# A change to a kernel

A Trainium2 kernel in Tile. Each change is traced through the code before it is run; then its result is given, and at the end why.

## The inputs

From the reference program:

~~~python
D_MODEL = 1024
BATCH = 1
SEQ = 512
DEPTH = 2
D_BRANCH = 512
D_MIX = 3 * D_BRANCH
A_HEADS = 4
A_QK_DIM = 64
A_V_DIM = 2 * A_QK_DIM
A_QK_COLS = A_HEADS * 2 * A_QK_DIM
A_V_COLS = A_HEADS * A_V_DIM
B_HEADS = 4
B_QK_DIM = 64
B_V_DIM = 128
B_QK_COLS = B_HEADS * B_QK_DIM
B_V_COLS = B_HEADS * B_V_DIM
RET_CHUNK = 128
ROPE_BASE = 10000.0
C_GROUPS = 4
C_GROUP_DIM = D_BRANCH // C_GROUPS
POOL_WINDOWS = (2, 4, 8, 16)
NUM_BUCKETS = 32
MAX_DISTANCE = 128
Q_BLOCK = 128
EPS = 1e-6
COLUMN_SIZES = (A_QK_COLS, A_QK_COLS, A_V_COLS, D_BRANCH,
                B_QK_COLS, B_QK_COLS, B_V_COLS, D_BRANCH,
                D_BRANCH, D_BRANCH)
D_IN = 2 * A_QK_COLS + A_V_COLS + 2 * B_QK_COLS + B_V_COLS + 4 * D_BRANCH
kernel_name = "hybrid_diffattn_retention_pool_encoder"
_drawn_inputs = setup_inputs
def setup_inputs(seed: int = 0) -> dict:
    key = jax.random.key(seed)
    ks = jax.random.split(key, 11)
    x = jax.random.normal(ks[0], (BATCH, SEQ, D_MODEL), jnp.float32)
    norm_w = 1.0 + 0.05 * jax.random.normal(ks[1], (DEPTH, D_MODEL), jnp.float32)
    w_in = jax.random.normal(ks[2], (DEPTH, D_MODEL, D_IN), jnp.float32) * D_MODEL ** -0.5
    diff_lambda = 0.1 * jax.random.normal(ks[3], (DEPTH, 4, A_QK_DIM), jnp.float32)
    diff_subln_w = 1.0 + 0.05 * jax.random.normal(ks[4], (DEPTH, A_V_DIM), jnp.float32)
    e = jnp.stack([5.0 + jnp.arange(B_HEADS, dtype=jnp.float32),
                   5.5 + jnp.arange(B_HEADS, dtype=jnp.float32)])
    ret_decay_logit = (jnp.log(jnp.power(2.0, e) - 1.0)[None]
                       + 0.05 * jax.random.normal(ks[5], (DEPTH, 2, B_HEADS), jnp.float32))
    pool_w = jax.random.normal(ks[6], (DEPTH, C_GROUPS, C_GROUP_DIM, C_GROUP_DIM), jnp.float32) * C_GROUP_DIM ** -0.5
    pool_scale = 0.5 + 0.1 * jax.random.normal(ks[7], (DEPTH, D_BRANCH), jnp.float32)
    w_out = jax.random.normal(ks[8], (DEPTH, D_MIX, D_MODEL), jnp.float32) * D_MIX ** -0.5
    rel_bias = 0.1 * jax.random.normal(ks[9], (NUM_BUCKETS, A_HEADS), jnp.float32)
    final_norm_w = 1.0 + 0.05 * jax.random.normal(ks[10], (D_MODEL,), jnp.float32)
    return {'x': x, 'norm_w': norm_w, 'w_in': w_in, 'diff_lambda': diff_lambda,
            'diff_subln_w': diff_subln_w, 'ret_decay_logit': ret_decay_logit,
            'pool_w': pool_w, 'pool_scale': pool_scale, 'w_out': w_out,
            'rel_bias': rel_bias, 'final_norm_w': final_norm_w}
def setup_inputs(seed=0):
    import zlib
    import numpy as np
    out = dict(_drawn_inputs(seed))
    spreads = {}
    factors = {'diff_lambda': 4.214, 'diff_subln_w': 3.336}
    for name, (base, spread) in spreads.items():
        noise = np.random.default_rng([zlib.crc32(name.encode()), seed]).standard_normal(out[name].shape)
        drawn = base * np.exp(spread * noise) if base else spread * noise
        out[name] = __import__('jax').numpy.asarray(drawn.astype(out[name].dtype))
    for name, factor in factors.items():
        out[name] = (out[name] * factor).astype(out[name].dtype)
    return out
~~~

## The kernel

This version passes the check below.

~~~python
import math
from contextlib import ExitStack
import numpy as np
import concourse.bass as bass
import concourse.tile as tile
from concourse import mybir
from concourse._compat import with_exitstack
from concourse.masks import make_identity
F32 = mybir.dt.float32
F32R = mybir.dt.float32r
AF = mybir.ActivationFunctionType
ALU = mybir.AluOpType
AX = mybir.AxisListType
P = 128
S = 512
D = 1024
KD = D // P
NT = S // P
DEPTH = 2
EPS = 1e-6
WINDOWS = (2, 4, 8, 16)
AQ, AK, AV, AG, BQ, BK, BV, BG, CU, CG = 0, 512, 1024, 1536, 2048, 2304, 2560, 3072, 3584, 4096
WBUFS = 5
PADL = 8
UW = PADL + S + 8
ORDER = "bv bqk0 bqk1 bg0 B0 cu0 cg0 bg1 B1 Cy0 cu1 cg1 bg2 B2 Cy1 cu2 cg2 bg3 B3 Cy2 cu3 cg3 qk0 av ag0 qk1 ag1 A0 Cy3 oC0 oC1 Am0 qk2 ag2 A1 Am1 qk3 ag3 A2 Am2 A3 oB0 oB1 oP0 oP1 Am3 oQ0 oQ1".split()
HIGH = {"A": 400, "Am": 400, "B": 0}
@with_exitstack
def trunk(ctx: ExitStack, tc: tile.TileContext, ins: dict, out: bass.AP):
    nc = tc.nc
    x_d = ins["x"][0]
    w_in, w_out = ins["w_in"], ins["w_out"]
    pool = ctx.enter_context(tc.tile_pool(name="sb", bufs=1))
    psum = ctx.enter_context(tc.tile_pool(name="ps", bufs=1, space=bass.MemoryType.PSUM))
    dram = ctx.enter_context(tc.tile_pool(name="dr", bufs=1, space=bass.MemoryType.DRAM))
    def sb(tag, shape, bufs=1, dt=F32, name=None):
        return pool.tile(list(shape), dt, tag=tag, bufs=bufs, name=name or tag)
    def bank(tag, bufs):
        return psum.tile([P, S], F32, tag=tag, bufs=bufs, name=tag)
    def pj():
        return bank("pj", 3)
    def lgp():
        return bank("lg", 2)
    def tpp():
        return bank("tp", 2)
    def ovp():
        return bank("ov", 1)
    def soft():
        return sb("soft", [P, S], 4)
    def ttile(shape=(P, 1024), dt=F32):
        return sb("T", shape, 4, dt)
    def mixed(tag):
        return sb(tag, [P, 2, S], 4, F32R)
    xt = [sb(f"x{t}", [P, D]) for t in range(NT)]
    def load_bcast(row):
        t = sb("wbc", [P, D])
        nc.sync.dma_start(t, row.partition_broadcast(P))
        return t
    nc.sync.dma_start(xt[0], x_d[0:P, :])
    nw = load_bcast(ins["norm_w"][0])
    ident = sb("ident", [P, P])
    make_identity(nc, ident)
    neghalf = sb("neghalf", [P, 4])
    nc.vector.memset(neghalf, -0.5)
    def g_cols(l, c):
        return [w_in[l, :, c:c + P].rearrange("(k p) c -> p k c", p=P)]
    def g_tok(l, c):
        return [w_in[l, g * 256:(g + 1) * 256, c:c + 512].rearrange("(k p) c -> p k c", p=P) for g in range(4)]
    def g_out(l, e0, half):
        return [w_out[l, e0 + g * 256:e0 + (g + 1) * 256, half * 512:(half + 1) * 512]
                .rearrange("(k p) c -> p k c", p=P) for g in range(2)]
    def unit_granules(l, u):
        if u in ("bv", "av"):
            return g_tok(l, BV if u == "bv" else AV)
        kind, i = u[:-1], int(u[-1])
        if kind in ("bg", "ag", "cu", "cg"):
            return g_cols(l, {"bg": BG, "ag": AG, "cu": CU, "cg": CG}[kind] + i * P)
        if kind == "bqk":
            return g_cols(l, BQ + i * P) + g_cols(l, BK + i * P)
        if kind == "qk":
            return g_cols(l, AQ + i * P) + g_cols(l, AK + i * P)
        if kind in ("oA", "oB", "oC"):
            return g_out(l, {"oA": 0, "oB": 512, "oC": 1024}[kind], i)
        if kind in ("oP", "oQ"):
            return g_out(l, 0, i)[0 if kind == "oP" else 1:][:1]
        return []
    granules = [g for l in range(DEPTH) for u in ORDER for g in unit_granules(l, u)]
    wt = []
    wstate = [0]
    def emit_granule():
        src = granules[len(wt)]
        shp = [P, src.shape[1], src.shape[2]]
        raw = sb("wraw", shp, 2)
        nc.sync.dma_start(raw, src)
        hi = sb("wh", shp, WBUFS, F32R)
        nc.scalar.copy(hi, raw)
        lo = sb("wl", shp, WBUFS, F32R)
        nc.vector.tensor_tensor(lo, raw, hi.bitcast(F32), op=ALU.subtract)
        wt.append((hi, lo))
    def take(n):
        i = wstate[0]
        wstate[0] += n
        while len(wt) < min(i + WBUFS, len(granules)):
            emit_granule()
        return wt[i:i + n]
    DUP = nc.gpsimd
    def split(dh, dl, src):
        nc.scalar.copy(dh, src)
        nc.vector.tensor_tensor(dl, src, dh.bitcast(F32), op=ALU.subtract)
    def rms_rows(t, wb, dst):
        st = sb("st", [P, 2], 4)
        nc.scalar.activation(dst, xt[t], AF.Square, accum_out=st[:, 0:1])
        nc.vector.tensor_scalar(st[:, 0:1], st[:, 0:1], 1.0 / D, EPS, op0=ALU.mult, op1=ALU.add)
        nc.gpsimd.tensor_tensor(st[:, 1:2], st[:, 0:1], neghalf[:, 0:1], op=ALU.pow)
        nc.vector.scalar_tensor_tensor(dst, xt[t], st[:, 1:2], wb, op0=ALU.mult, op1=ALU.mult)
    def transpose4(src, step=None):
        tp = tpp()
        for j in range(4):
            blk = src[:, j::4] if step else src[:, j * P:(j + 1) * P]
            nc.tensor.transpose(tp[:, j * P:(j + 1) * P], blk, ident)
        return tp.rearrange("p (j c) -> p j c", j=4)
    def norm_tile(t, wb, hh, hl):
        xs = ttile()
        rms_rows(t, wb, xs)
        for b in range(2):
            tv = transpose4(xs[:, b * 512:(b + 1) * 512])
            split(hh[:, b * 4:b * 4 + 4, t * P:(t + 1) * P], hl[:, b * 4:b * 4 + 4, t * P:(t + 1) * P], tv)
    def mm3(ps, lh, ll, rh, rl, first, last):
        nc.tensor.matmul(ps, lh, rh, start=first, stop=False)
        nc.tensor.matmul(ps, lh, rl, start=False, stop=False)
        nc.tensor.matmul(ps, ll, rh, start=False, stop=last)
    def mm_stacked(ps, qk, m, cols):
        nc.tensor.matmul(ps, qk[:, m, cols], qk[:, 2 + 2 * m, :], start=True, stop=False)
        nc.tensor.matmul(ps, qk[:, m, cols], qk[:, 3 + 2 * m, :], start=False, stop=True)
    def proj_tok(ps, gs, hh, hl, t):
        for k in range(KD):
            wh, wl = gs[k // 2]
            mm3(ps, hh[:, k, t * P:(t + 1) * P], hl[:, k, t * P:(t + 1) * P],
                wh[:, k % 2, :], wl[:, k % 2, :], k == 0, k == KD - 1)
    def proj_T(hh, hl):
        (wh, wl), = take(1)
        ps = pj()
        for k in range(KD):
            mm3(ps, wh[:, k, :], wl[:, k, :], hh[:, k, :], hl[:, k, :], k == 0, k == KD - 1)
        return ps
    def gate(hh, hl):
        ps = proj_T(hh, hl)
        g = sb("gate", [P, S], 2)
        nc.scalar.activation(g, ps, AF.Tanh, scale=0.5)
        nc.vector.scalar_tensor_tensor(g, g, 1.0, ps, op0=ALU.add, op1=ALU.mult)
        return g
    def stack_halves(dst, slots, src, scale, dup):
        for m in range(2):
            a, b = slice(64 * m, 64 * m + 64), slice(64 - 64 * m, P - 64 * m)
            s0 = slots + (2 * m if dup else m)
            hi = dst[a, s0, :]
            lo = dst[a, s0 + 1, :] if dup else dst[b, s0, :]
            if scale is None:
                split(hi, lo, src[a, :])
            else:
                nc.scalar.activation(hi, src[a, :], AF.Copy, scale=scale)
                nc.vector.scalar_tensor_tensor(lo, src[a, :], scale, hi.bitcast(F32), op0=ALU.mult, op1=ALU.subtract)
            if dup:
                DUP.tensor_copy(dst[b, s0:s0 + 2, :], dst[a, s0:s0 + 2, :].bitcast(F32))
    def headnorm(ov, scale, g):
        o = sb("hn", [P, S], 1)
        nc.scalar.copy(o, ov)
        og = sb("og", [P, S], 1)
        nc.vector.scalar_tensor_tensor(og, ov, scale, g, op0=ALU.mult, op1=ALU.mult)
        tv = transpose4(o, step=4)
        st = sb("st4", [P, 8], 2)
        for j in range(4):
            nc.scalar.activation(o[:, j * P:(j + 1) * P], tv[:, j, :], AF.Square, accum_out=st[:, j:j + 1])
        nc.vector.tensor_scalar(st[:, 0:4], st[:, 0:4], 1.0 / P, EPS, op0=ALU.mult, op1=ALU.add)
        nc.gpsimd.tensor_tensor(st[:, 4:8], st[:, 0:4], neghalf, op=ALU.pow)
        row = dram.tile([S], F32, tag="row", bufs=4, name="row")
        nc.sync.dma_start(row.rearrange("(p j) -> p j", j=4), st[:, 4:8])
        rb = o
        nc.sync.dma_start(rb, row.partition_broadcast(P))
        nc.vector.tensor_tensor(og, og, rb, op=ALU.mult)
        return og
    def out_half(ms, half, after=None):
        ne = len(ms)
        gs = take(ne // 2)
        for t in range(NT):
            ps = pj()
            for e in range(ne):
                wh, wl = gs[e // 2]
                mm3(ps, ms[e][:, 0, t * P:(t + 1) * P], ms[e][:, 1, t * P:(t + 1) * P],
                    wh[:, e % 2, :], wl[:, e % 2, :], e == 0, e == ne - 1)
            xs = xt[t][:, half * 512:(half + 1) * 512]
            nc.vector.tensor_tensor(xs, xs, ps, op=ALU.add)
            if after is not None:
                after(t)
    lam_t = [sb(f"lam{l}", [P, 1]) for l in range(DEPTH)]
    cols = sb("cols", [P, 10])
    gdram = dram.tile([4, 1024], F32, tag="gd", name="gd")
    ddram = dram.tile([8, 1024], F32, tag="dd", name="dd")
    edge = sb("edge", [P, 26])
    cosT = sb("cos", [P, S])
    sinT = sb("sin", [P, S])
    def small_tables():
        for q in range(4):
            nc.sync.dma_start(cosT[32 * q:32 * q + 32, :], ins["c_cos"])
            nc.sync.dma_start(sinT[32 * q:32 * q + 32, :], ins["c_sin"][q % 2])
        dec = sb("dec", [8, 16])
        z = dec[:, 0:2]
        for l in range(DEPTH):
            for d in range(2):
                nc.sync.dma_start(dec[4 * l:4 * l + 4, d:d + 1], ins["ret_decay_logit"][l, d].unsqueeze(1))
        az = dec[:, 2:4]
        nc.vector.tensor_scalar(az, z, -1.0, None, op0=ALU.mult)
        nc.vector.tensor_tensor(az, az, z, op=ALU.max)
        y = dec[:, 4:6]
        nc.scalar.activation(y, az, AF.Exp, scale=-1.0)
        s = dec[:, 6:8]
        nc.vector.tensor_scalar(s, y, 2.0, None, op0=ALU.add)
        nc.vector.reciprocal(s, s)
        nc.vector.tensor_tensor(s, s, y, op=ALU.mult)
        s2 = dec[:, 8:10]
        nc.vector.tensor_tensor(s2, s, s, op=ALU.mult)
        acc = dec[:, 10:12]
        nc.vector.memset(acc, 1.0 / 21.0)
        for k in range(9, -1, -1):
            nc.vector.tensor_tensor(acc, acc, s2, op=ALU.mult)
            nc.vector.tensor_scalar(acc, acc, 1.0 / (2 * k + 1), None, op0=ALU.add)
        nc.vector.tensor_tensor(acc, acc, s, op=ALU.mult)
        lg = dec[:, 12:14]
        nc.vector.tensor_scalar(lg, z, 0.0, None, op0=ALU.min)
        nc.vector.scalar_tensor_tensor(lg, acc, -2.0, lg, op0=ALU.mult, op1=ALU.add)
        nb = dec[:, 14:15]
        nc.vector.tensor_scalar(nb, lg[:, 1:2], -1.0, None, op0=ALU.mult)
        dist = ttile()
        nc.sync.dma_start(dist[0:8, :], ins["c_dist"].partition_broadcast(8))
        arg = ttile()
        nc.vector.tensor_scalar(arg[0:8, :], dist[0:8, :], lg[:, 0:1], None, op0=ALU.mult)
        nc.vector.scalar_tensor_tensor(arg[0:8, :], dist[0:8, :], nb, arg[0:8, :], op0=ALU.mult, op1=ALU.min)
        nc.scalar.activation(arg[0:8, :], arg[0:8, :], AF.Exp)
        nc.sync.dma_start(ddram, arg[0:8, :])
        rows = soft()
        nc.sync.dma_start(rows[0:2, 0:P], ins["diff_subln_w"])
        nc.sync.dma_start(rows[2:10, 0:P], ins["pool_scale"].rearrange("l (g c) -> (l g) c", c=P))
        tp = tpp()
        nc.tensor.transpose(tp[:, 0:10], rows[0:10, 0:P], ident[0:10, 0:10])
        for l in range(DEPTH):
            lam_init = 0.8 - 0.6 * math.exp(-0.3 * l)
            nc.vector.tensor_scalar(cols[:, l:l + 1], tp[:, l:l + 1], 0.5 * (1.0 - lam_init), None, op0=ALU.mult)
        nc.vector.tensor_scalar(cols[:, 2:10], tp[:, 2:10], 0.5, None, op0=ALU.mult)
        nc.sync.dma_start(edge, ins["c_edge"].partition_broadcast(P))
        oh = ttile()
        nc.sync.dma_start(oh[0:32, :], ins["c_onehot"])
        rb = sb("rb", [32, 4])
        nc.sync.dma_start(rb, ins["rel_bias"])
        gsb = ttile()
        for i in range(2):
            ps = lgp()
            nc.tensor.matmul(ps[0:4, :], rb, oh[0:32, i * 512:(i + 1) * 512], start=True, stop=True)
            nc.vector.tensor_copy(gsb[0:4, i * 512:(i + 1) * 512], ps[0:4, :])
        nc.sync.dma_start(gdram, gsb[0:4, :])
        dl = soft()
        nc.sync.dma_start(dl, ins["diff_lambda"].rearrange("l a d -> (l a d)").partition_broadcast(P))
        dv = dl.rearrange("p (l a b d) -> p l a b d", l=2, a=2, b=2)
        pr = soft()[:, 0:256].rearrange("p (l a d) -> p l a d", l=2, a=2)
        nc.vector.tensor_tensor(pr, dv[:, :, :, 0, :], dv[:, :, :, 1, :], op=ALU.mult)
        ls = sb("ls", [P, 4])
        nc.vector.tensor_reduce(ls, pr.rearrange("p l a d -> p (l a) d"), axis=AX.X, op=ALU.add)
        nc.scalar.activation(ls, ls, AF.Exp)
        for l in range(DEPTH):
            lam_init = 0.8 - 0.6 * math.exp(-0.3 * l)
            nc.vector.tensor_tensor(lam_t[l], ls[:, 2 * l:2 * l + 1], ls[:, 2 * l + 1:2 * l + 2], op=ALU.subtract)
            nc.vector.tensor_scalar(lam_t[l], lam_t[l], lam_init, None, op0=ALU.add)
    def toeplitz(src, row):
        t = sb("wide", [P, 896], 1)
        nc.sync.dma_start(t, bass.AP(src.tensor, src[row:row + 1, :].offset, [[1, P], [1, 896]]))
        return t
    def toep_tile(t, i):
        return t[:, i * P:i * P + S][:, ::-1]
    class Layer:
        def __init__(self, l):
            self.l = l
            self.hh, self.hl = sb("hh", [P, KD, S], 1, F32R), sb("hl", [P, KD, S], 1, F32R)
            self.gates, self.qk, self.og = {}, {}, {}
            self.mix = {"A": {}, "B": {}, "C": {}}
        def norm(self, t, wb):
            norm_tile(t, wb, self.hh, self.hl)
        def values(self):
            self.vh, self.vl = sb("vh", [P, NT, 512], 1, F32R), sb("vl", [P, NT, 512], 1, F32R)
            gs = take(4)
            for t in range(NT):
                ps = pj()
                proj_tok(ps, gs, self.hh, self.hl, t)
                split(self.vh[:, t, :], self.vl[:, t, :], ps)
        def to_mixed(self, branch, h, og):
            m = mixed("mB" if branch == "B" else "mAC")
            split(m[:, 0, :], m[:, 1, :], og)
            self.mix[branch][h] = m
        def gate(self, key):
            self.gates[key] = gate(self.hh, self.hl)
        def rotated(self):
            ps = proj_T(self.hh, self.hl)
            sw = soft()
            for q in range(4):
                a, b = 32 * q, 32 * (q ^ 1)
                nc.scalar.copy(sw[a:a + 32, :], ps[b:b + 32, :])
            r = soft()
            nc.vector.tensor_tensor(r, ps, cosT, op=ALU.mult)
            nc.vector.tensor_tensor(sw, sw, sinT, op=ALU.mult)
            nc.vector.tensor_tensor(r, r, sw, op=ALU.add)
            return r
        def b_qk(self, pr):
            t = sb("qk", [P, 6, S], 2, F32R)
            stack_halves(t, 0, self.rotated(), None, False)
            stack_halves(t, 2, self.rotated(), None, True)
            self.qk["B", pr] = t
        def b_head(self, h):
            dt_ = toeplitz(ddram, 4 * self.l + h)
            qk = self.qk["B", h // 2]
            ov = ovp()
            for m in range(NT):
                lg = lgp()
                ms = slice(m * P, (m + 1) * P)
                s0 = 2 + 2 * (h % 2)
                nc.tensor.matmul(lg, qk[:, s0, ms], qk[:, h % 2, :], start=True, stop=False)
                nc.tensor.matmul(lg, qk[:, s0 + 1, ms], qk[:, h % 2, :], start=False, stop=True)
                s = soft()
                nc.vector.scalar_tensor_tensor(s, lg, 0.125, toep_tile(dt_, m), op0=ALU.mult, op1=ALU.mult)
                it = ttile([P, 2, S], F32R)
                split(it[:, 0, :], it[:, 1, :], s)
                mm3(ov, self.vh[:, m, h * P:(h + 1) * P], self.vl[:, m, h * P:(h + 1) * P],
                    it[:, 0, :], it[:, 1, :], m == 0, m == NT - 1)
            self.to_mixed("B", h, headnorm(ov, 0.5, self.gates["bg", h]))
        def a_qk(self, h):
            t = sb("qk", [P, 6, S], 2, F32R)
            stack_halves(t, 0, proj_T(self.hh, self.hl), 0.125, False)
            stack_halves(t, 2, proj_T(self.hh, self.hl), None, True)
            self.qk["A", h] = t
        def a_head(self, h):
            qk = self.qk["A", h]
            bt = toeplitz(gdram, h)
            ov = ovp()
            for half in range(2):
                ah, al = ttile([P, NT, 256], F32R), ttile([P, NT, 256], F32R)
                for i2 in range(2):
                    i = half * 2 + i2
                    st = sb("sm", [P, 8], 4)
                    e = []
                    for mp in range(2):
                        lg = lgp()
                        mm_stacked(lg, qk, mp, slice(i * P, (i + 1) * P))
                        s = soft()
                        nc.vector.tensor_tensor_reduce(s, lg, toep_tile(bt, i), scale=1.0, scalar=-3e38,
                                                       op0=ALU.add, op1=ALU.max, accum_out=st[:, mp:mp + 1])
                        nc.vector.tensor_scalar(st[:, 2 + mp:3 + mp], st[:, mp:mp + 1], -1.0, None, op0=ALU.mult)
                        nc.scalar.activation(s, s, AF.Exp, bias=st[:, 2 + mp:3 + mp], accum_out=st[:, 4 + mp:5 + mp])
                        e.append(s)
                    nc.vector.reciprocal(st[:, 6:8], st[:, 4:6])
                    nc.vector.tensor_tensor(st[:, 7:8], st[:, 7:8], lam_t[self.l], op=ALU.mult)
                    nc.scalar.activation(e[1], e[1], AF.Copy, scale=st[:, 7:8])
                    nc.vector.scalar_tensor_tensor(e[0], e[0], st[:, 6:7], e[1], op0=ALU.mult, op1=ALU.subtract)
                    tv = transpose4(e[0])
                    split(ah[:, :, i2 * P:(i2 + 1) * P], al[:, :, i2 * P:(i2 + 1) * P], tv)
                for kt in range(NT):
                    mm3(ov[:, half * 256:(half + 1) * 256], self.vh[:, kt, h * P:(h + 1) * P],
                        self.vl[:, kt, h * P:(h + 1) * P], ah[:, kt, :], al[:, kt, :], kt == 0, kt == NT - 1)
            self.og[h] = headnorm(ov, cols[:, self.l:self.l + 1], self.gates["ag", h])
        def c_pool(self, gi):
            if gi == 0:
                pw = sb("wraw", [P, 8, P], 2)[:, 0:4, :]
                nc.sync.dma_start(pw, ins["pool_w"][self.l].rearrange("g c d -> c g d"))
                self.pwh, self.pwl = sb("pwh", [P, 4, P], 1, F32R), sb("pwl", [P, 4, P], 1, F32R)
                split(self.pwh, self.pwl, pw)
            w = WINDOWS[gi]
            hw = w // 2
            ps = proj_T(self.hh, self.hl)
            u = sb("u", [P, UW], 1)
            nc.gpsimd.memset(u[:, 0:PADL], 0.0)
            nc.gpsimd.memset(u[:, PADL + S:UW], 0.0)
            nc.scalar.copy(u[:, PADL:PADL + S], ps)
            c = sb("uc", [P, UW], 1)
            n, step, cur = UW, 1, u
            while step < w:
                n -= step
                nc.vector.tensor_tensor(c[:, 0:n], cur[:, 0:n], cur[:, step:step + n], op=ALU.add)
                cur = c
                step *= 2
            ws = c[:, PADL - hw:PADL - hw + S]
            nc.vector.tensor_tensor(ws[:, 0:hw], ws[:, 0:hw], edge[:, 2 * hw - 2 - gi:3 * hw - 2 - gi], op=ALU.mult)
            if hw > 1:
                nc.vector.tensor_tensor(ws[:, S - hw + 1:S], ws[:, S - hw + 1:S], edge[:, 3 * hw - 2 - gi:4 * hw - 3 - gi], op=ALU.mult)
            nc.vector.scalar_tensor_tensor(ws, ws, 1.0 / w, u[:, PADL:PADL + S], op0=ALU.mult, op1=ALU.subtract)
            m = mixed("mAC")
            split(m[:, 0, :], m[:, 1, :], ws)
            self.mix["C"][gi] = m
        def c_mix(self, gi):
            m = self.mix["C"][gi]
            y = pj()
            mm3(y, self.pwh[:, gi, :], self.pwl[:, gi, :], m[:, 0, :], m[:, 1, :], True, True)
            cc = 2 + 4 * self.l + gi
            g = self.gates["cg", gi]
            nc.vector.scalar_tensor_tensor(g, y, cols[:, cc:cc + 1], g, op0=ALU.mult, op1=ALU.mult)
            split(m[:, 0, :], m[:, 1, :], g)
        def run(self, u, after):
            if u in ("bv", "av"):
                self.values()
                return
            kind, i = u[:-1], int(u[-1])
            if kind in ("bg", "ag", "cg"):
                self.gate((kind, i))
            elif kind == "bqk":
                self.b_qk(i)
            elif kind == "B":
                self.b_head(i)
            elif kind == "qk":
                self.a_qk(i)
            elif kind == "A":
                self.a_head(i)
            elif kind == "Am":
                self.to_mixed("A", i, self.og[i])
            elif kind == "cu":
                self.c_pool(i)
            elif kind == "Cy":
                self.c_mix(i)
            else:
                br, es = {"oP": ("A", (0, 1)), "oQ": ("A", (2, 3))}.get(kind, (kind[1], range(4)))
                out_half([self.mix[br][e] for e in es], i, after)
    lay = Layer(0)
    for t in range(NT):
        if t > 0:
            nc.sync.dma_start(xt[t], x_d[t * P:(t + 1) * P, :])
        lay.norm(t, nw)
        emit_granule()
    for l in range(DEPTH):
        nxt = None
        for n, u in enumerate(ORDER):
            if l == 0 and n == 1:
                small_tables()
            if u == ORDER[-1]:
                if l + 1 < DEPTH:
                    nw = load_bcast(ins["norm_w"][l + 1])
                    nxt = Layer(l + 1)
                    def after(t):
                        nxt.norm(t, nw)
                else:
                    fw = load_bcast(ins["final_norm_w"])
                    def after(t):
                        y = ttile()
                        rms_rows(t, fw, y)
                        nc.sync.dma_start(out[0, t * P:(t + 1) * P, :], y)
            if u[:-1] in HIGH:
                with tc.high_priority(HIGH[u[:-1]]):
                    lay.run(u, None)
            else:
                lay.run(u, after if u == ORDER[-1] else None)
        lay = nxt
def _constants():
    lin = np.linspace(0.0, 1.0, 32, dtype=np.float32)
    theta = np.float32(1.0) / (10000.0 ** lin.astype(np.float64)).astype(np.float32)
    ang = (theta[:, None] * np.arange(S, dtype=np.float32)[None, :]).astype(np.float64)
    cos = np.cos(ang).astype(np.float32)
    sin = np.sin(ang).astype(np.float32)
    rel = 511 - np.arange(1024)
    dist = rel.astype(np.float32)
    onehot = np.zeros((32, 1024), np.float32)
    for j, r in enumerate(rel):
        n = abs(int(r))
        b = n
        if n >= 8:
            b = 8
            while b < 15 and n * n >= 64 * 2 ** (b - 7):
                b += 1
        onehot[b + (16 if r > 0 else 0), j] = 1.0
    edge = np.ones(26, np.float32)
    for gi, w in enumerate(WINDOWS):
        hw = w // 2
        o = 2 * hw - 2 - gi
        for p in range(hw):
            edge[o + p] = w / (p + hw)
        for i, p in enumerate(range(S - hw + 1, S)):
            edge[o + hw + i] = w / (S - (p - hw))
    return {
        "c_cos": cos,
        "c_sin": np.stack([-sin, sin]),
        "c_dist": dist,
        "c_onehot": onehot,
        "c_edge": edge,
    }
_INS = ["x", "norm_w", "w_in", "diff_lambda", "diff_subln_w", "ret_decay_logit", "pool_w", "pool_scale", "w_out",
        "rel_bias", "final_norm_w"]
def kernel(**inputs):
    import concourse.bacc as bacc
    from concourse.bass_utils import run_bass_kernel_spmd
    nc = bacc.Bacc("TRN2", target_bir_lowering=False, num_devices=1, dynamic_dma_scratch_size=1024)
    arrays, aps = {}, {}
    values = {n: np.ascontiguousarray(inputs[n]) for n in _INS}
    values.update(_constants())
    for name, a in values.items():
        arrays[f"in_{name}"] = a
        aps[name] = nc.dram_tensor(f"in_{name}", a.shape, mybir.dt.from_np(a.dtype), kind="ExternalInput").ap()
    o = nc.dram_tensor("out_0", (1, S, D), F32, kind="ExternalOutput").ap()
    with tile.TileContext(nc, schedule_with_timeline_sim=True) as tc:
        trunk(tc, aps, o)
    r = run_bass_kernel_spmd(nc, [arrays], core_ids=[0])
    return r.results[0]["out_0"]
~~~

## The check

Each version is built for the chip and then run in the instruction-level simulator with its race detector on. The run must end, and the outputs must be finite and agree with the reference within bounds. A version can fail by a data race, a semaphore race, a deadlock, NaN or inf, wrong values, a read of memory that it has not written, or a refusal by the build. The simulator fills memory that was never written with NaN and refuses most reads of bytes that still belong to an earlier tile. Tile gives a tile its slot at its first write; tiles of one tag take their slots in the order in which the code first writes them, while other ready work may be reordered; a deadlock over slots is found when the kernel is built.

## Change 1, to the kernel above

~~~diff
--- before.py
+++ after.py
@@ -5,7 +5,6 @@
 import concourse.tile as tile
 from concourse import mybir
 from concourse._compat import with_exitstack
-from concourse.masks import make_identity
 F32 = mybir.dt.float32
 F32R = mybir.dt.float32r
 AF = mybir.ActivationFunctionType
@@ -24,19 +23,247 @@
 PADL = 8
 UW = PADL + S + 8
 ORDER = "bv bqk0 bqk1 bg0 B0 cu0 cg0 bg1 B1 Cy0 cu1 cg1 bg2 B2 Cy1 cu2 cg2 bg3 B3 Cy2 cu3 cg3 qk0 av ag0 qk1 ag1 A0 Cy3 oC0 oC1 Am0 qk2 ag2 A1 Am1 qk3 ag3 A2 Am2 A3 oB0 oB1 oP0 oP1 Am3 oQ0 oQ1".split()
-HIGH = {"A": 400, "Am": 400, "B": 0}
+HIGH = {"A": 2000, "Am": 2000, "B": 300}
+def _axes(text):
+    out, group = [], None
+    for w in text.replace("(", " ( ").replace(")", " ) ").split():
+        if w == "(":
+            group = []
+        elif w == ")":
+            out.append(group)
+            group = None
+        elif group is not None:
+            group.append(w)
+        else:
+            out.append([w])
+    return out
+class View:
+    def __init__(self, base, p0, p1, idx, steps):
+        self.base, self.p0, self.p1, self.idx, self.steps = base, p0, p1, idx, steps
+    def __getitem__(self, key):
+        key = key if isinstance(key, tuple) else (key,)
+        a, b, _ = key[0].indices(self.p1 - self.p0)
+        return View(self.base, self.p0 + a, self.p0 + b, self.idx[key[1:]], self.steps + (("get", key),))
+    def bitcast(self, dt):
+        return View(self.base, self.p0, self.p1, self.idx, self.steps + (("bitcast", dt),))
+    def rearrange(self, pattern, **sizes):
+        if self.base.space == "dram":
+            return View(self.base, self.p0, self.p1, self.idx, self.steps + (("rearrange", pattern, sizes),))
+        lhs, rhs = (_axes(t) for t in pattern.split("->"))
+        dims = {}
+        for group, n in zip(lhs[1:], self.idx.shape):
+            known = 1
+            for g in group:
+                known *= sizes.get(g, 1)
+            for g in group:
+                dims[g] = sizes.get(g, n // known)
+        flat = [g for group in lhs[1:] for g in group]
+        want = [g for group in rhs[1:] for g in group]
+        idx = self.idx.reshape([dims[g] for g in flat]).transpose([flat.index(g) for g in want])
+        idx = idx.reshape([math.prod(dims[g] for g in group) for group in rhs[1:]])
+        return View(self.base, self.p0, self.p1, idx, self.steps + (("rearrange", pattern, sizes),))
+    def partition_broadcast(self, n):
+        return View(self.base, self.p0, self.p1, self.idx, self.steps + (("pbroadcast", n),))
+    def toeplitz(self, row):
+        return View(self.base, self.p0, self.p1, self.idx, self.steps + (("toeplitz", row),))
+    def mask(self):
+        if self.base.space == "dram":
+            return 1
+        m = np.zeros(self.base.free, np.uint8)
+        m[self.idx.reshape(-1)] = 1
+        return int.from_bytes(np.packbits(m).tobytes(), "big")
+    def resolve(self):
+        t = self.base.real
+        for step in self.steps:
+            if step[0] == "get":
+                t = t[step[1]]
+            elif step[0] == "bitcast":
+                t = t.bitcast(step[1])
+            elif step[0] == "rearrange":
+                t = t.rearrange(step[1], **step[2])
+            elif step[0] == "pbroadcast":
+                t = t.partition_broadcast(step[1])
+            else:
+                t = bass.AP(t.tensor, t[step[1]:step[1] + 1, :].offset, [[1, P], [1, 896]])
+        return t
+class Base:
+    def __init__(self, space, tag, shape, bufs, dt):
+        self.space, self.tag, self.shape, self.bufs, self.dt = space, tag, list(shape), bufs, dt
+        self.free = math.prod(shape[1:])
+        self.writes, self.reads, self.left, self.slot, self.real, self.last = [], [], 0, None, None, 0
+class Op:
+    __slots__ = ("engine", "method", "args", "kw", "deps", "users", "bases", "prio", "need", "ready", "end", "time",
+                 "kind", "hold", "unit", "nb", "start")
+LATENCY = {("PE", "PE"): 0, ("DVE", "DVE"): 60, ("ACT", "ACT"): 60, ("POOL", "POOL"): 60, ("SP", "SP"): 0}
+class Recorder:
+    def __init__(self):
+        self.ops, self.boost, self.unit = [], 0, ""
+        for name, engine in (("tensor", "PE"), ("vector", "DVE"), ("scalar", "ACT"), ("gpsimd", "POOL"), ("sync", "SP")):
+            setattr(self, name, _Engine(self, name, engine))
+    def tile(self, space, tag, shape, bufs, dt):
+        b = Base(space, tag, shape, bufs, dt)
+        return View(b, 0, shape[0], np.arange(b.free).reshape(shape[1:]), ())
+    def add(self, name, engine, method, args, kw):
+        op = Op()
+        op.engine, op.method, op.args, op.kw = engine, (name, method), args, kw
+        op.prio, op.unit = len(self.ops) - self.boost, self.unit
+        outs = [args[0]] + ([kw["accum_out"]] if "accum_out" in kw else [])
+        ins = [v for v in list(args[1:]) + [x for k, x in kw.items() if k != "accum_out"] if isinstance(v, View)]
+        deps, bases = {}, []
+        for views, write in ((ins, False), (outs, True)):
+            for v in views:
+                if not isinstance(v, View):
+                    continue
+                b, m = v.base, v.mask()
+                if b not in bases:
+                    bases.append(b)
+                def hits(entries):
+                    return [e for e in entries if e[1] < v.p1 and v.p0 < e[2] and e[3] & m]
+                for e in hits(b.writes) + (hits(b.reads) if write else []):
+                    if e[0] is not op:
+                        deps[id(e[0])] = e[0]
+                entry = (op, v.p0, v.p1, m)
+                if write:
+                    def covered(e):
+                        return v.p0 <= e[1] and e[2] <= v.p1 and not e[3] & ~m and e[0] is not op
+                    b.writes = [e for e in b.writes if not covered(e)] + [entry]
+                    b.reads = [e for e in b.reads if not covered(e)]
+                else:
+                    b.reads.append(entry)
+        for b in bases:
+            b.left += 1
+        op.bases, op.deps, op.users = bases, list(deps.values()), []
+        op.time, op.hold = cost(engine, method, args, kw)
+        self.ops.append(op)
+    def schedule(self):
+        for op in self.ops:
+            op.need, op.ready, op.end = len(op.deps), 0, None
+            for d in op.deps:
+                d.users.append(op)
+        fifo, slots = {}, {}
+        first = set()
+        for op in self.ops:
+            op.nb = 0
+            for b in op.bases:
+                if id(b) not in first:
+                    first.add(id(b))
+                    fifo.setdefault(b.tag, []).append((b, op))
+                    slots.setdefault(b.tag, [(0, i) for i in range(b.bufs)])
+                    op.nb += 1
+        heads = {t: 0 for t in fifo}
+        free = {e: 0 for e in ("PE", "DVE", "ACT", "POOL", "SP")}
+        pools = {e: [] for e in free}
+        bus, order = 0, []
+        def enable(op):
+            if op.need == 0 and op.nb == 0:
+                pools[op.engine].append(op)
+        def grant(tag):
+            q = fifo[tag]
+            while heads[tag] < len(q) and slots[tag]:
+                b, op = q[heads[tag]]
+                slots[tag].sort()
+                t, i = slots[tag].pop(0)
+                b.slot = i
+                heads[tag] += 1
+                op.ready = max(op.ready, t)
+                op.nb -= 1
+                enable(op)
+        for op in self.ops:
+            if op.need == 0 and op.nb == 0:
+                pools[op.engine].append(op)
+        for tag in fifo:
+            grant(tag)
+        while len(order) < len(self.ops):
+            best = None
+            for e, pl in pools.items():
+                if pl:
+                    t = max(free[e], min(op.ready for op in pl))
+                    if best is None or t < best[0]:
+                        best = (t, e)
+            assert best is not None, "the order of the units leaves every engine waiting"
+            t, e = best
+            pl = pools[e]
+            op = min((o for o in pl if o.ready <= t + SLACK[e]), key=lambda o: o.prio)
+            pl.remove(op)
+            start = max(t, op.ready)
+            op.start = start
+            free[e] = start + op.hold
+            if e == "SP":
+                bus = max(bus, start + 1500) + op.time
+                op.end = bus + 900
+            else:
+                op.end = start + op.time
+            order.append(op)
+            for b in op.bases:
+                b.left -= 1
+                b.last = max(b.last, op.end + 60)
+                if b.left == 0:
+                    slots[b.tag].append((b.last, b.slot))
+                    grant(b.tag)
+            for u in op.users:
+                u.need -= 1
+                u.ready = max(u.ready, op.end + LATENCY.get((op.engine, u.engine), 250 if "PE" in (op.engine, u.engine) else 130))
+                enable(u)
+        self.span = max(op.end for op in order)
+        return order
+class _Engine:
+    def __init__(self, rec, name, engine):
+        self._rec, self._name, self._engine = rec, name, engine
+    def __getattr__(self, method):
+        return lambda *args, **kw: self._rec.add(self._name, self._engine, method, args, kw)
+SLACK = {"PE": 40, "DVE": 40, "ACT": 40, "POOL": 0, "SP": 0}
+def cost(engine, method, args, kw):
+    out = args[0]
+    n = out.idx.size if isinstance(out, View) else 0
+    psum = any(isinstance(a, View) and a.base.space == "psum" for a in args)
+    if engine == "PE":
+        if method == "transpose":
+            return 109, 109
+        f32 = args[1].base.dt == F32 and not any(s[0] == "bitcast" for s in args[1].steps)
+        if f32:
+            return 2 * 110 + 4 * n * 0.417, 2 * 110 + 4 * n * 0.417
+        t = max(107, n * 0.417) + 2.5
+        return t, t
+    if engine == "SP":
+        nbytes = (out.p1 - out.p0) * n * 4 if isinstance(out, View) and out.base.space != "dram" else P * D * 4
+        if isinstance(out, View) and out.base.space == "dram":
+            nbytes = 16384
+        return nbytes / 360.0, 460
+    if engine == "DVE":
+        if method == "tensor_tensor":
+            t = 1.041 * n + 69
+        elif method == "scalar_tensor_tensor":
+            t = 1.041 * n + 127
+        elif method == "tensor_scalar":
+            t = (1.17 if psum else 0.64) * n + 69
+        elif method == "tensor_copy":
+            t = (1.04 if psum else 0.521) * n + 68
+        elif method == "reciprocal":
+            t = 6.2 * n + 69
+        else:
+            t = 1.041 * max(n, 2) + 75
+        return t, t
+    if engine == "ACT":
+        t = 0.833 * n + (52 if psum else 94)
+        for k in ("bias", "scale"):
+            t += 93 * isinstance(kw.get(k), View)
+        t += 93 * ("accum_out" in kw)
+        return t, t
+    if method == "tensor_tensor":
+        return 300 + 164 * n, 300 + 164 * n
+    return 60 + 1.3 * n, 60 + 1.3 * n
 @with_exitstack
 def trunk(ctx: ExitStack, tc: tile.TileContext, ins: dict, out: bass.AP):
-    nc = tc.nc
+    nc = Recorder()
     x_d = ins["x"][0]
     w_in, w_out = ins["w_in"], ins["w_out"]
     pool = ctx.enter_context(tc.tile_pool(name="sb", bufs=1))
     psum = ctx.enter_context(tc.tile_pool(name="ps", bufs=1, space=bass.MemoryType.PSUM))
     dram = ctx.enter_context(tc.tile_pool(name="dr", bufs=1, space=bass.MemoryType.DRAM))
     def sb(tag, shape, bufs=1, dt=F32, name=None):
-        return pool.tile(list(shape), dt, tag=tag, bufs=bufs, name=name or tag)
+        return nc.tile("sb", tag, shape, bufs, dt)
     def bank(tag, bufs):
-        return psum.tile([P, S], F32, tag=tag, bufs=bufs, name=tag)
+        return nc.tile("psum", tag, [P, S], bufs, F32)
     def pj():
         return bank("pj", 3)
     def lgp():
@@ -59,7 +286,7 @@
     nc.sync.dma_start(xt[0], x_d[0:P, :])
     nw = load_bcast(ins["norm_w"][0])
     ident = sb("ident", [P, P])
-    make_identity(nc, ident)
+    nc.sync.dma_start(ident, ins["c_ident"])
     neghalf = sb("neghalf", [P, 4])
     nc.vector.memset(neghalf, -0.5)
     def g_cols(l, c):
@@ -103,7 +330,7 @@
         while len(wt) < min(i + WBUFS, len(granules)):
             emit_granule()
         return wt[i:i + n]
-    DUP = nc.gpsimd
+    DUP = nc.vector
     def split(dh, dl, src):
         nc.scalar.copy(dh, src)
         nc.vector.tensor_tensor(dl, src, dh.bitcast(F32), op=ALU.subtract)
@@ -173,7 +400,7 @@
             nc.scalar.activation(o[:, j * P:(j + 1) * P], tv[:, j, :], AF.Square, accum_out=st[:, j:j + 1])
         nc.vector.tensor_scalar(st[:, 0:4], st[:, 0:4], 1.0 / P, EPS, op0=ALU.mult, op1=ALU.add)
         nc.gpsimd.tensor_tensor(st[:, 4:8], st[:, 0:4], neghalf, op=ALU.pow)
-        row = dram.tile([S], F32, tag="row", bufs=4, name="row")
+        row = nc.tile("dram", "row", [S], 4, F32)
         nc.sync.dma_start(row.rearrange("(p j) -> p j", j=4), st[:, 4:8])
         rb = o
         nc.sync.dma_start(rb, row.partition_broadcast(P))
@@ -194,8 +421,8 @@
                 after(t)
     lam_t = [sb(f"lam{l}", [P, 1]) for l in range(DEPTH)]
     cols = sb("cols", [P, 10])
-    gdram = dram.tile([4, 1024], F32, tag="gd", name="gd")
-    ddram = dram.tile([8, 1024], F32, tag="dd", name="dd")
+    gdram = nc.tile("dram", "gd", [4, 1024], 1, F32)
+    ddram = nc.tile("dram", "dd", [8, 1024], 1, F32)
     edge = sb("edge", [P, 26])
     cosT = sb("cos", [P, S])
     sinT = sb("sin", [P, S])
@@ -271,7 +498,7 @@
             nc.vector.tensor_scalar(lam_t[l], lam_t[l], lam_init, None, op0=ALU.add)
     def toeplitz(src, row):
         t = sb("wide", [P, 896], 1)
-        nc.sync.dma_start(t, bass.AP(src.tensor, src[row:row + 1, :].offset, [[1, P], [1, 896]]))
+        nc.sync.dma_start(t, src.toeplitz(row))
         return t
     def toep_tile(t, i):
         return t[:, i * P:i * P + S][:, ::-1]
@@ -446,12 +673,21 @@
                         y = ttile()
                         rms_rows(t, fw, y)
                         nc.sync.dma_start(out[0, t * P:(t + 1) * P, :], y)
-            if u[:-1] in HIGH:
-                with tc.high_priority(HIGH[u[:-1]]):
-                    lay.run(u, None)
-            else:
-                lay.run(u, after if u == ORDER[-1] else None)
+            nc.boost, nc.unit = HIGH.get(u[:-1], 0), u
+            lay.run(u, after if u == ORDER[-1] else None)
+            nc.boost = 0
         lay = nxt
+    pools = {"sb": pool, "psum": psum, "dram": dram}
+    with tc.manual_schedule():
+        for op in nc.schedule():
+            for b in op.bases:
+                if b.real is None:
+                    name = f"{b.tag}_{b.slot}"
+                    b.real = pools[b.space].tile(b.shape, b.dt, tag=name, bufs=1, name=name)
+            def real(v):
+                return v.resolve() if isinstance(v, View) else v
+            name, method = op.method
+            getattr(getattr(tc.nc, name), method)(*[real(a) for a in op.args], **{k: real(v) for k, v in op.kw.items()})
 def _constants():
     lin = np.linspace(0.0, 1.0, 32, dtype=np.float32)
     theta = np.float32(1.0) / (10000.0 ** lin.astype(np.float64)).astype(np.float32)
@@ -478,6 +714,7 @@
         for i, p in enumerate(range(S - hw + 1, S)):
             edge[o + hw + i] = w / (S - (p - hw))
     return {
+        "c_ident": np.eye(P, dtype=np.float32),
         "c_cos": cos,
         "c_sin": np.stack([-sin, sin]),
         "c_dist": dist,
~~~

### Trace

1. The diff, in order.
 - `make_identity` import dropped.
 - `HIGH` becomes A 2000, Am 2000, B 300.
 - New `View`, `Base`, `Op`, `Recorder`, `_Engine`, `cost`: every instruction is recorded, given dependences by partition range and element mask, list-scheduled, then replayed.
 - `nc = Recorder()`; `sb`, `bank`, `row`, `gdram`, `ddram` become recorded tiles.
 - `ident` is loaded by DMA from new `c_ident`.
 - `DUP` moves from `nc.gpsimd` to `nc.vector`.
 - `toeplitz` becomes a View step.
 - The unit loop sets `nc.boost`; replay is inside `tc.manual_schedule()`, with real tiles tagged `f"{b.tag}_{b.slot}"`, bufs=1.
 - `c_ident` is added to the constants.

2. `ident`: is it written before the first transpose? `nc.sync.dma_start(ident, ins["c_ident"])` writes [128,128]; `values.update(_constants())` puts the name into `aps`. Each transpose reads `ident`, so `hits(b.writes)` makes it depend on the DMA. Sound.

3. `DUP.tensor_copy(dst[b, s0:s0+2, :], dst[a, ...].bitcast(F32))` on VectorE: one SBUF input, one SBUF output, 64 partitions starting at 0 or 64. A single tensor input cannot form the two-input quadrant case. Legal as far as the Trainium skill states.

4. View indexing. `t[:, i*P:i*P+S][:, ::-1]` reverses `idx`; the mask is unaffected. `dl.rearrange("p (l a b d) -> ...", l=2, a=2, b=2)` gives d = 512/8 = 64; `dv[:, :, :, 0, :]` indexes a (2,2,2,64) array. The 1-D `row` has free = 1, p1 = 512, and its `rearrange` takes the dram branch. `accum_out` is an output; `bias`, `scale` and positional scalar views are inputs. `resolve` replays the same operations as before. No mismatch arises.

5. Slots: can a new tile take a slot too early? `b.left` counts all ops touching the base before scheduling starts; a slot returns only at `b.left == 0`, after the last op has been appended to `order`. The next base's first op is appended later. On replay, tag `T_2` with bufs=1 therefore sees every accessor of the old tile before the new first write, and Tile adds the waits. PSUM: 3 pj + 2 lg + 2 tp + 1 ov = 8 banks of 2 KiB, as before. SBUF tags keep their counts and largest shapes.

6. Can slots deadlock? Gates have 2 slots: cg3, ag0 and ag1 are live together in code order, and Cy3 stands after ag1. ag1's projection holds one of 3 pj banks, while A0 needs no pj; A0's `headnorm` releases ag0, and Cy3 can use another pj bank. The wait resolves. `qk` (2): qk0 takes the slot of bqk0, free after B1; qk2 follows A0. `mAC` (4): Am0 follows oC1. `og` (1): each Am precedes the next A. No cycle is seen.

7. Accumulation order in one PSUM tile. Each `matmul` is recorded as a write of `args[0]`, so matmuls to the same columns chain through `hits(b.writes)`. What about two groups in one bank? `a_head` writes `ov[:, half * 256:(half + 1) * 256]`. Half 0 has mask columns 0..255, half 1 columns 256..511. `e[3] & m` is 0, so no dependence is recorded between the halves. Both lie in one 2 KiB bank and all four quadrants.

8. Does that matter? Half 1's first matmul has `start=first` true at kt = 0. The Trainium skill's PSUM page says a first matmul clears the written bits of the whole bank over its quadrants, not just its columns; a later non-first matmul from another open group then overwrites its partial sum. So half 0 must finish kt = 3 before half 1 starts. Nothing in the recorder says so; only `prio` favours half 0 when both are ready.

9. Can half 1 be ready while half 0 is not finished? Half 0's kt-th triple needs `self.vh[:, kt, ...]` and `self.vl[:, kt, ...]`. For A0 these come from unit av, which lies after qk0 in ORDER. A0 carries boost 2000, and its logits need only qk0 and the `wide` table, not av. So A0's softmax runs alongside av's projection.
 Call T0 the end of qk0's projections. av does 4 tiles of 24 matmuls at about 216 ns, 5.2 us each, so vh[:,0..3] follow around T0+5.5, 11, 16 and 21 us, pushed to about 26 by A0's PE work of roughly 1.3 us per i.
 A0: stacking ends near T0+3; one i has a latency near 7 us and a rate near 3.5 us (DVE about 2.8 us per i; `soft` lets two i be in flight). `ah` of half 0 is ready near T0+13, of half 1 near T0+20.

10. Run it. At T0+13 half 0 runs kt = 0 and 1, then kt = 2 when vh[:,2] lands. kt = 3 is waiting for av's fourth tile. Near T0+20 half 1's `ah`, `al` are written and vh[:,0] is long there. Its `op.need` reaches 0 and it enters the PE pool; being boosted, it goes before av's remaining matmuls. Its start clears the bank's bits. On the chip, half 0's kt = 3 first product later has `start=False` but finds clear bits in columns 0..255 and overwrites the sum of kt = 0..2.

11. Does something else hold half 1 back? T has 4 slots: ah0, al0, ah1, al1 fit together, since B3's `it` tiles were consumed earlier. `lg`, `tp` and `sm` cycle freely. `ov` belongs to A0 already. B3 has freed vh, as its products precede bg3's gate while cu3, cg3 and qk0 still follow. Nothing blocks it. Tile's bank tracking acts on the replayed order and cannot restore the code order.

12. For A1 to A3 the values are complete; half 0's chain is then ready as a whole and its lower `prio` keeps it first. The exposure is head 0, in both layers.

13. Other shared banks: `transpose4` writes four column blocks of one `tp` bank, but nothing accumulates there. In `headnorm` the squares overwrite `o`, whose mask meets all four transposes' reads, so they wait.

14. Weighing: the slot, view and identity mechanics hold. The missing order between the two halves of `ov` is a definite gap, and the estimated timing of A0 against av opens it by several microseconds, though the times are estimates. On the chip the loss would be three quarters of the key blocks for 256 queries of a head: finite, well outside a bound. Forecast: wrong values.

Verdict before the run: it gives wrong values (chance of passing: 27 in 100).

### Result

The version deadlocked.

~~~text
DeadlockException: Deadlock detected!
Tile u_0_74 (needed by I-75, InstMemset from kernel.py::690) is waiting for a slot of tag 'u_0' (without tag= or offset=, a tile's tag is its name) of pool 'sb' (bufs=1); all of that tag's slots are held by u_0_67.
Tile T_0_144 (needed by I-145, InstDMACopy from kernel.py::690) is waiting for a slot of tag 'T_0' (without tag= or offset=, a tile's tag is its name) of pool 'sb' (bufs=1); all of that tag's slots are held by T_0_104.
If the tiles on a line above must be live at the same time, raise bufs= for their tag or give some of them another tag.
  line 737, in kernel: with tile.TileContext(nc, schedule_with_timeline_sim=True) as tc:
~~~

## Trying a fix

I-75, an `InstMemset`, needs u_0_74 while u_0_67 still holds the only `u_0` slot. `c_pool` clears two pads, columns 0..7 and 520..527. `schedule` counts `nb` only on the first pad's memset. The second overlaps nothing earlier, so `need` and `nb` are both 0, and the right pads of later `u` tiles enter the POOL pool at once. Names are made after scheduling, when every slot is known, so replay asks for `u_0` early. The second line likely follows: `rms_rows` queues its `pow` on POOL behind I-75, so an `xs` such as T_0_104 stays held. Every later access must follow its tile's first one; `add` covers all tiles (`gsb`, `qk`, `hh`, `sm`). Order by overlap alone also leaves out `ov`'s halves (step 8), so PSUM masks become whole banks.

~~~diff
--- before.py
+++ after.py
@@ -68,5 +68,5 @@
         return View(self.base, self.p0, self.p1, self.idx, self.steps + (("toeplitz", row),))
     def mask(self):
-        if self.base.space == "dram":
+        if self.base.space in ("dram", "psum"):
             return 1
         m = np.zeros(self.base.free, np.uint8)
@@ -92,4 +92,5 @@
         self.free = math.prod(shape[1:])
         self.writes, self.reads, self.left, self.slot, self.real, self.last = [], [], 0, None, None, 0
+        self.first = None
 class Op:
     __slots__ = ("engine", "method", "args", "kw", "deps", "users", "bases", "prio", "need", "ready", "end", "time",
@@ -133,4 +134,7 @@
         for b in bases:
             b.left += 1
+            b.first = b.first or op
+            if b.first is not op:
+                deps[id(b.first)] = b.first
         op.bases, op.deps, op.users = bases, list(deps.values()), []
         op.time, op.hold = cost(engine, method, args, kw)
~~~

Each access now depends on its tile's first operation, which alone waits for the slot, so replay cannot open a tile before its predecessor's last access. All added edges point backward in the code, and no slot count or space total changes. Whole-bank masks finish half 0 of `ov` before half 1 clears the bits. The remaining risk is a wait among `gate`, `pj` and `T` slots, or a replay fault that the early deadlock hid. Chance of passing: 85 in 100.

The patched version passed the check.

The pass confirms that the patched version builds, ends and stays within bounds; it was not run on a chip. It does not show whether the whole-bank PSUM mask was needed: the first-access dependence is the only hunk that orders the memsets of `u`, and wrong values from `ov` were never seen. The first-access dependence cures the fault and gives up only writing a tile's other parts before its first. Counting `nb` on each access in `schedule` is another place to mend.

## Why change 1 failed

The rule comes from the recorder's own code: a slot is waited for by the one op that `fifo` holds for a tile, so each other op on that tile has to follow it or wait for the same grant, and a write with no inputs to a part that no earlier op touched gets no such order from overlap. Before the change Tile itself gave slots and ordered these memsets against them.

On a chip. The build stops while the instructions are being ordered, so no program exists and nothing reaches a chip.

The trace in hindsight. Step 5 failed. "The next base's first op is appended later" equates the first op in code order with the first op scheduled. Listing ops with `op.need == 0 and op.nb == 0` at the start would have shown the right-edge memsets. No step took up `c_pool`'s memsets.

Step 6's "No cycle is seen" looked at units in code order, not at the emitted order, and omitted `u`. Step 14's "slot, view and identity mechanics hold" rests on step 5.

Steps 7 and 8 named a second gap, the unordered halves of `ov`. The missing dependence is real by the masks, and the PSUM rule on clearing a whole bank's bits supports the concern. The timing in steps 9 and 10 was estimated, and no run shows the wrong values that step 14 forecast. The patched version lacks the gap, since its whole-bank masks put writes to one PSUM tile in code order where their partitions overlap.

To carry over. Where a hand-written scheduler replaces Tile's ordering and grants a slot to one op per tile, check that every other op on that tile depends on that op or waits for the same grant, above all writes to disjoint parts with no inputs, such as memsets.
